# A change to a kernel

A Trainium2 kernel in raw Bass. Each change is traced through the code before it is run; then its result is given, and at the end why.

## The inputs

From the reference program:

~~~python
D_MODEL = 1024
BATCH = 1
SEQ = 512
DEPTH = 2
DEC_BATCH = 8
DEC_SEQ = 16
PAST_LEN = 512
CHUNK = 64
Q_BLOCK = 128
MIX_DIM = D_MODEL
D_FF = 2816
FFN_RES = 0.5
EPS = 1e-6
MLA_HEADS = 8
MLA_NOPE = 64
MLA_ROPE = 32
MLA_V = 64
MLA_Q_LORA = 256
MLA_KV_LORA = 128
ROPE_THETA = 10000.0
MLA_SCALE = (MLA_NOPE + MLA_ROPE) ** -0.5
ML_HEADS = 4
ML_DK = 64
ML_DV = 64
ML_CONV = 4
HG_HEADS = 4
HG_DK = 64
HG_DV = 64
SPLIT_SIZES = (MLA_Q_LORA, MLA_KV_LORA, MLA_ROPE,
               2 * ML_HEADS * ML_DK, ML_HEADS * ML_DV, ML_HEADS * ML_DV, ML_HEADS, ML_HEADS,
               HG_HEADS * HG_DK, HG_HEADS * HG_DK, HG_HEADS * HG_DV, HG_HEADS * HG_DV)
IN_DIM = sum(SPLIT_SIZES)
kernel_name = 'hybrid_stream_mla_mlstm_hgrn2_step'
~~~

The reference program's inputs, by name, type and shape:

~~~text
x_prompt: float32 [1, 512, 1024]
x_sample: float32 [8, 16, 1024]
cache_ckv: float32 [2, 8, 512, 128]
cache_kpe: float32 [2, 8, 512, 32]
state_mlstm_c: float32 [2, 8, 4, 64, 64]
state_mlstm_n: float32 [2, 8, 4, 64]
state_mlstm_m: float32 [2, 8, 4]
state_mlstm_conv: float32 [2, 8, 3, 512]
state_hgrn: float32 [2, 8, 4, 64, 64]
ln_gains: float32 [2, 6, 1024]
w_ffn_in: float32 [2, 2, 1024, 5632]
w_ffn_out: float32 [2, 2, 2816, 1024]
w_in: float32 [2, 1024, 2472]
w_out: float32 [2, 1024, 1024]
mla_q_norm: float32 [2, 256]
mla_kv_norm: float32 [2, 128]
mla_w_uq: float32 [2, 256, 768]
mla_w_uk: float32 [2, 128, 8, 64]
mla_w_uv: float32 [2, 128, 8, 64]
ml_conv_w: float32 [2, 4, 512]
ml_conv_b: float32 [2, 512]
ml_gate_bias: float32 [2, 2, 4]
hg_lb_raw: float32 [2, 256]
hg_norm: float32 [2, 64]
~~~

## The kernel

This version passes the check below. Parts that the changes do not touch are left out, as marked.

~~~python
from contextlib import ExitStack
import numpy as np
import concourse.bass as bass
from concourse import mybir
F32 = mybir.dt.float32
F32R = mybir.dt.float32r
U8 = mybir.dt.uint8
ACT = mybir.ActivationFunctionType
ALU = mybir.AluOpType
AX_X = mybir.AxisListType.X
P = 128
LAYERS, D, DFF = 2, 1024, 2816
TP, NSEQ, TS = 512, 8, 16
# ... lines 14 to 21 left out
H, NOPE, ROPE, QL, KVL = 8, 64, 32, 256, 128
# ... lines 23 to 83 left out
LEVEL_STEPS = [(n, tuple(range(t, min(t + 2, PT_ if n < 3 else TILES))))
# ... lines 85 to 120 left out
    def __init__(self, sem, per_layer, credit=0):
        self.sem, self.per_layer, self.credit = sem, per_layer, credit
    def nth(self, l, k):
        return self.sem, l * self.per_layer + (k + 1 + self.credit)
class Step:
    def __init__(self, event, k):
        self.event, self.sem, self.k = event, event.sem, k
    def nth(self, l, k):
        return self.event.nth(l, self.k + k)
class Chain:
    def __init__(self, eng, sem):
        self.eng, self.sem, self.n = eng, sem, 0
# ... lines 133 to 136 left out
def encoder(nc, A, O):
# ... lines 138 to 149 left out
    Y = tile(ctx, "y", [P, KD, T])
# ... lines 151 to 197 left out
    PS = ctx.enter_context(nc.psum_tensor("ps", [P, 8, 512], F32))
# ... lines 199 to 239 left out
    HF = tile(s_hg, "hf", [P, 2, T])
# ... lines 241 to 265 left out
    KDF = tile(s_ho, "kdf", [P, 2, T])
# ... lines 267 to 327 left out
    BC, KK = HF, Y[:, 6:8, :]
# ... lines 329 to 368 left out
    NT = H * PT_
    s_ps, nm_sb, exp_sb = event("s_ps", NT), event("nm_sb", NT), event("exp_sb", NT)
    t_ps, pt_sb = event("t_ps", NT), event("pt_sb", NT)
    pv_ps = event("pv_ps", NT // 2)
# ... lines 373 to 377 left out
    sp_sb, spt_ps, spt_sb = event("sp_sb", NSEQ), event("spt_ps", NSEQ), event("spt_sb", NSEQ)
    spv_ps, ol_sb = event("spv_ps", NSEQ), event("ol_sb", NSEQ)
# ... lines 380 to 402 left out
    NLV = len(LEVEL_STEPS)
    lv_ps, lv_sb = event("lv_ps", NLV), event("lv_sb", NLV)
    kd_sb, qe_sb, hmsk_sb = event("kd_sb", 2), event("qe_sb", 2), event("hmsk_sb", 1)
# ... lines 406 to 473 left out
    def _(sp):
# ... lines 475 to 518 left out
        def mixers(l):
# ... lines 520 to 534 left out
            sp.wait_ge(*lv_sb.nth(l, NLV - 1))
# ... lines 536 to 594 left out
    def _(pe):
# ... lines 596 to 903 left out
        def level_step(l, m):
# ... lines 905 to 910 left out
            if m:
                pe.wait_ge(*lv_sb.nth(l, m - 1))
            w = P // 2 if n < NLEV - 1 else P
            for i, t in enumerate(tiles):
                cut = slice(t * P, (t + 1) * P)
                for h in range(MH):
# ... lines 917 to 919 left out
                    else:
                        k_, q_ = KK[rows, h // 2, cut], HQ[rows, h // 2, cut]
# ... lines 922 to 952 left out
                pe.wait_ge(*q_ready.nth(l, 2 * h + 1))
                pe.wait_ge(*qk_sb.nth(l, 2 * h + 1))
                pe.wait_ge(*kt_sb.nth(l, h))
                if h == 0:
                    pe.wait_ge(*kt_rope.nth(l, 0))
            if n >= 2:
                pe.wait_ge(*exp_sb.nth(l, n - 2))
            pe.matmul(PS[:, 3 + n % 2, 0:(i + 1) * P], QT[:, h % 2, i * P:(i + 1) * P],
                      KT[:, h % 2, 0:(i + 1) * P], start=True, stop=True).then_inc(s_ps.sem, 1)
        def attend_transpose(l, n):
            h, i = divmod(n, PT_)
            pe.wait_ge(*exp_sb.nth(l, n))
            if n:
                pe.wait_ge(*pt_sb.nth(l, n - 1))
            for k in range(i + 1):
                mm = pe.transpose(PS[:, 5, k * P:(k + 1) * P], PB[:, n % 2, k * P:(k + 1) * P], IDENT[:, :])
            mm.then_inc(t_ps.sem, 1)
        def attend_values(l, n):
            h, i = divmod(n, PT_)
            pe.wait_ge(*pt_sb.nth(l, n))
            if i == 0 and h > 1:
                pe.wait_ge(*o_sb.nth(l, h // 2 - 1))
            for k in range(i + 1):
                for e in range(2):
                    mm = pe.matmul(PS[64 * e:64 * e + 64, 6, i * P:(i + 1) * P],
                                   VM[:, k, (h - 1 + e) * 64:(h + e) * 64], weights_of(h - 1 + e, i)[:, k * P:(k + 1) * P],
                                   start=k == 0, stop=k == i, skip_group_check=True)
            mm.then_inc(pv_ps.sem, 1)
        def pair_rows(l, pair):
            pe.wait_ge(*rs_sb.nth(l, pair))
            pe.wait_ge(*kt_sb.nth(l, min(2 * pair + 3, H - 1)))
            for i in range(PT_):
                for e in range(2):
                    mm = pe.matmul(PS[64 * e:64 * e + 64, 7, i * P:(i + 1) * P], RS[:, i, e:e + 1].broadcast_to([P, 64]),
                                   IDENT[:, :], start=True, stop=True)
            mm.then_inc(rb_ps.sem, 1)
        def gate_columns(l):
            pe.wait_ge(*ge_sb.nth(l, 0))
            pe.wait_ge(ml_in, (l + 1) * 64)
            pe.wait_ge(*ql_sb.nth(l, H - 1))
            pe.wait_ge(*q_ready.nth(l, 2 * H - 1))
            pe.wait_ge(*qk_sb.nth(l, 2 * H - 1))
            held(pe)
            for t in range(TILES):
                pe.transpose(psf[:, t * P:(t + 1) * P], G3[:, t * P:(t + 1) * P], IDENT[:, :])
            for g in range(2):
                mm = pe.matmul(PS[:, 1, 256 + g * 12:256 + (g + 1) * 12], SELG[0:MH, g, :], WIE[:, :],
                               start=True, stop=True)
            mm.then_inc(gt_ps.sem, 1)
        def stream_keys(l, b):
            c = b % CBUF
            pe.wait_ge(cache_in[c], (l * CACHE_TURNS[c] + (b // CBUF + 1)) * 32)
            if b:
                pe.wait_ge(*ct_sb.nth(l, b - 1))
            for k in range(4):
                pe.transpose(PS[:, 0, k * P:(k + 1) * P], CC[c][:, k, :], IDENT[:, :])
        def stream_rope_keys(l, b):
            for k in range(4):
                mm = pe.transpose(PS[0:ROPE, 1, k * P:(k + 1) * P], CK[b % CBUF][:, k, :], IDENT[:, :])
            mm.then_inc(ct_ps.sem, 1)
        def stream_scores(l, b):
            pe.wait_ge(*ct_sb.nth(l, b))
            if b:
                pe.wait_ge(*sexp_sb.nth(l, b - 1))
            ql = QLAT[:, b, :, :].rearrange("c h t -> c (h t)")
            qp = QPE[:, b, :, :].rearrange("c h t -> c (h t)")
            qn = QPE[0:ROPE, b, :, :].rearrange("c h t -> c (h t)")
            pe.matmul(PS[:, 4, :], ql, CT[:, b % 2, :], start=True, stop=False)
            pe.matmul(PS[:, 4, :], qp, KPT[:, b % 2, 0:PAST], start=False, stop=True)
            pe.matmul(PS[:, 5, 0:TS], ql, CKVT[:, TP + b * TS:TP + (b + 1) * TS], start=True, stop=False)
            pe.matmul(PS[:, 5, 0:TS], qn, KN[:, b * TS:(b + 1) * TS], start=False, stop=True)\
                .then_inc(ss_ps.sem, 1)
        def stream_transpose(l, b):
            if b:
                pe.wait_ge(*spt_sb.nth(l, b - 1))
            pe.wait_ge(*sp_sb.nth(l, b))
            if b >= 2:
                pe.wait_ge(*ol_sb.nth(l, b - 2))
            for k in range(4):
                pe.transpose(PS[:, 2, k * P:(k + 1) * P], SP[:, b % 2, k * P:(k + 1) * P], IDENT[:, :])
# ... lines 1033 to 1038 stand in the diff
                               start=k == 0, stop=k == 4)
            mm.then_inc(spv_ps.sem, 1)
        def mla(l):
            mla_prep(l)
            attend_scores(l, 0)
            attend_scores(l, 1)
            pe.wait_ge(*cn_sb.nth(l, 0))
            head_queries(l, 1, 0)
            head_latents(l, 0)
            attend_transpose(l, 0)
            for n in range(NT):
                h, i = divmod(n, PT_)
                if i == 1 and h + 1 < H:
                    head_queries(l, h + 1, 1)
                if n + 2 < NT:
                    attend_scores(l, n + 2)
                if i == 0 and h % 2 and h + 1 < H:
                    pair_keys(l, h // 2 + 1)
                if i == 2 and h + 2 < H:
                    head_queries(l, h + 2, 0)
                if i == 3 and h + 1 < H:
                    head_latents(l, h + 1)
                if n + 1 < NT:
                    attend_transpose(l, n + 1)
                if n % 8 == 2 and n > 8:
                    pair_rows(l, n // 8 - 1)
                if n == NT - 3:
                    gate_columns(l)
                if n == NT - 1:
                    pe.wait_ge(*gt_sb.nth(l, 0))
                    stream_keys(l, 0)
                    stream_rope_keys(l, 0)
                if h % 2:
                    attend_values(l, n)
            pair_rows(l, H // 2 - 1)
            pe.wait_ge(*exp_sb.nth(l, NT - 1))
            held(pe)
            spin(PS[:, 4, :], 2)
            pe.wait_ge(*kn_sb.nth(l, 0))
            pe.wait_ge(*pn_zero.nth(l, 1))
            stream_scores(l, 0)
            pe.wait_ge(*o_sb.nth(l, H // 2 - 1))
            level_step(l, 0)
            stream_keys(l, 1)
            stream_rope_keys(l, 1)
            level_step(l, 1)
            stream_transpose(l, 0)
            stream_scores(l, 1)
            level_step(l, 2)
            m = 3
            for b in range(NSEQ):
                if b + 2 < NSEQ:
                    stream_keys(l, b + 2)
                    stream_rope_keys(l, b + 2)
                level_step(l, m)
                if b + 1 < NSEQ:
# ... lines 1095 to 1113 stand in the diff
                if t:
                    pe.wait_ge(*wexp_sb.nth(l, t - 1))
                else:
                    pe.wait_ge(*mr_sb.nth(l, 0))
                mask = MASKR[:, t // PT_, :].unsqueeze(1).broadcast_to([P, MH, P])
                pe.matmul(PS[:, 0, :], IDR[:, :], mask, start=True, stop=False, skip_group_check=True)
                for h in range(MH):
                    mm = pe.matmul(PS[:, 0, h * P:(h + 1) * P], SEL[:, h, :], UB[:, 1, cut],
                                   start=False, stop=True, skip_group_check=True)
                mm.then_inc(nb_ps.sem, 1)
                if t == 0:
                    pe.wait_ge(*csilu_sb.nth(l, 1))
                    pe.wait_ge(*spt_sb.nth(l, NSEQ - 1))
                else:
                    pe.wait_ge(*wt_sb.nth(l, t - 1))
                    pe.wait_ge(*kw_sb.nth(l, t - 1))
                    if t >= 2:
                        pe.wait_ge(*qg_sb.nth(l, t - 2))
                for h in range(MH):
                    rows = slice(64 * (h % 2), 64 * (h % 2) + 64)
                    pe.matmul(PS[:, 1 + h % 2, h // 2 * P:h // 2 * P + P], QKC[rows, 2 + h // 2, cut],
                              QKC[rows, h // 2, cut], start=True, stop=True)
                for g in range(2):
                    pe.transpose(PS[:, 1, 256 + g * P:256 + (g + 1) * P], QKC[:, 2 + g, cut], IDENT[:, :])
                    if t:
                        pe.matmul(PS[:, 2, 256 + g * P:256 + (g + 1) * P], SELG[:, g, :], UB[:, 0, cut],
                                  start=True, stop=True)
                if t:
                    pe.wait_ge(*kdt_sb.nth(l, t - 1))
                else:
                    pe.wait_ge(*kd_sb.nth(l, 1))
                    pe.wait_ge(*mla_done.nth(l, 0))
                for g in range(2):
                    mm = pe.transpose(PS[:, 3, g * P:(g + 1) * P], KDF[:, g, cut], IDENT[:, :])
                mm.then_inc(mk_ps.sem, 1)
            def mlstm_out(t):
                cut = slice(t * P, (t + 1) * P)
                if t:
                    pe.wait_ge(*hm_sb.nth(l, t - 1))
                    pe.wait_ge(*qg_sb.nth(l, t - 1))
                if 0 < t < PT_:
                    pe.wait_ge(*cst_sb.nth(l, t - 1))
                    for g in range(2):
                        pe.matmul(PS[:, 5, g * 130:(g + 1) * 130], QG[:, g, cut], CST[:, g, :],
                                  start=g == 0, stop=False, skip_group_check=True)
                if t == PT_:
                    pe.wait_ge(*qm_sb.nth(l, 0))
                    pe.wait_ge(ml_st, (l + 1) * 128)
                    for i in range(4):
                        own = slice(32 * i, 32 * i + 32)
                        for g in range(2):
                            for b in range(2):
                                pe.matmul(PS[own, 5, g * 130:(g + 1) * 130], QM[:, g, b, own], CSS[:, g, 2 * i + b, :],
                                          start=g == 0 and b == 0, stop=False, skip_group_check=True)
                pe.wait_ge(*wt_sb.nth(l, t))
                for h in range(MH):
                    mm = pe.matmul(PS[:, 5, h * AUG:(h + 1) * AUG], WT[:, t % 2, h, :], VA[:, t, h, :],
                                   start=t == 0 and h == 0, stop=True, skip_group_check=True)
                mm.then_inc(mo_ps.sem, 1)
            def mlstm_update(t):
                pe.wait_ge(*kw_sb.nth(l, t))
                if t:
                    pe.wait_ge(*cst_sb.nth(l, t - 1))
                kw = KW[:, t % 2, :, :].rearrange("p h d -> p (h d)")
                for g in range(2):
                    mm = pe.matmul(PS[:, 6, g * 130:(g + 1) * 130], kw[:, g * P:(g + 1) * P],
                                   VA[:, t, 2 * g:2 * g + 2, :], start=True, stop=True)
                mm.then_inc(upd_ps.sem, 1)
            def sample_mlstm_update():
                pe.wait_ge(*kw_sb.nth(l, PT_))
                pe.wait_ge(*kdt_sb.nth(l, PT_))
                pe.wait_ge(*msk_sb.nth(l, 0))
                kw = KW[:, PT_ % 2, :, :].rearrange("p h d -> p (h d)")
                for h in range(MH):
                    row = 64 * (h % 2)
                    for k in range(2):
                        mm = pe.matmul(PS[row:row + 64, 2 * (h // 2) + k, 0:4 * AUG], kw[:, h * DK:(h + 1) * DK],
                                       VMSK[:, 4 * k:4 * k + 4, h * AUG:(h + 1) * AUG], start=True, stop=True)
                mm.then_inc(csu_ps.sem, 1)
            def hgrn_out(t):
# ... lines 1194 to 1206 left out
                if 0 < t < PT_:
                    pe.wait_ge(*qe_sb.nth(l, 1))
# ... lines 1209 to 1304 left out
    def _(act):
# ... lines 1306 to 1554 left out
        def proj(l):
            for n in range(PROJ_UNITS):
# ... lines 1557 to 1584 left out
                if n == 3:
                    act.wait_ge(*zs_sb.nth(l, 0))
                    run(KK, KK, ACT.Exp).then_inc(zk_sb.sem, 1)
# ... lines 1588 to 1591 left out
        def mla(l):
# ... lines 1593 to 1677 left out
            for n in range(NT):
# ... lines 1679 to 1683 left out
                if n + 1 < NT:
# ... lines 1685 to 1687 left out
                if n + 2 < NT:
# ... lines 1689 to 1706 left out
                if n == NT - 3:
# ... lines 1708 to 1733 left out
            for b in range(NSEQ):
# ... lines 1735 to 1749 left out
                if b == 5:
                    act.wait_ge(*kd_sb.nth(l, 0))
                    run(KDF[:, :, :], KDF[:, :, :], ACT.Exp)
                    run(EBL[:, :, 0:PT_], BC[:, :, ENDS_P], ACT.Exp)
                    run(EBL[:, :, PT_:12], BC[:, :, ENDS_S], ACT.Exp).then_inc(qe_sb.sem, 1)
# ... lines 1755 to 1868 left out
    def _(dve):
        chain = Chain(dve, dve_chain)
        V = nc.vector
# ... lines 1872 to 2157 left out
        def hgrn_log_sigmoids(l):
# ... lines 2159 to 2161 left out
            V.tensor_tensor(KK, ZL, HF[:, :, :], ALU.subtract).then_inc(zs_sb.sem, 1)
# ... lines 2163 to 2258 left out
        def mla(l):
# ... lines 2260 to 2281 left out
            def level(m):
# ... lines 2283 to 2286 left out
                else:
                    dve.wait_ge(*lv_sb.nth(l, m - 1))
# ... lines 2289 to 2302 left out
                ins.then_inc(lv_sb.sem, 1)
            zf, ab = R[0:MH, :], GB[0:MH, 1, :]
            lf, bc, a2, li, a = UB[0:MH, 0, :], UB[0:MH, 1, :], UB[0:MH, 0, :], GB[0:MH, 0, :], G3[0:MH, :]
            g, mt = R[0:MH, :], GB[0:MH, 0, :]
            def gate_magnitude():
                dve.wait_ge(*ga_sb.nth(l, 0))
                V.scalar_tensor_tensor(out=ab, in0=zf, scalar=-1.0, in1=zf, op0=ALU.mult, op1=ALU.max)\
                    .then_inc(gab_sb.sem, 1)
            def gate_forget():
                dve.wait_ge(*gl_sb.nth(l, 0))
                dve.wait_ge(level_in, (l + 1) * 64)
                chain.link(V.scalar_tensor_tensor(out=lf, in0=zf, scalar=0.0, in1=ab, op0=ALU.min,
                                                  op1=ALU.subtract))
            def gate_sums():
                chain.link(V.tensor_tensor_scan(bc, GOING[:, :], lf, 0.0, ALU.mult, ALU.add))
            def gate_sources():
                dve.wait_ge(*ml_zero.nth(l, 0))
                chain.link(V.tensor_tensor(a, li, bc, ALU.subtract))
                V.tensor_copy(a2, a)
            def gate_starts():
                dve.wait_ge(hg_in, l * 80 + 16)
                V.tensor_copy(DROP[:, P:TP:P], UB[0:MH, 1, P - 1:TP - 1:P])
                V.memset(MPV[:, 0:1], 0.0)
                chain.link(V.tensor_copy(MPV[:, PT_:12], M0[:, :]))
                chain.link(V.tensor_tensor(UB[0:MH, 0, TP:T:TS], G3[0:MH, TP:T:TS], M0[:, :], ALU.max))
            def gate_maxima():
                chain.link(V.tensor_tensor_scan(g, DROP, a2, 0.0, ALU.add, ALU.max))
            def gate_ends():
                V.tensor_copy(GE[:, 0:PT_], R[0:MH, ENDS_P])
                V.tensor_copy(GE[:, PT_:12], R[0:MH, ENDS_S])
                chain.link(V.tensor_tensor(mt, bc, g, ALU.add))
                chain.link(V.tensor_copy(MPV[:, 1:PT_], GB[0:MH, 0, P - 1:TP - 1:P]))
            GATE_CUTS = ((slice(0, TP), 0, PT_, P), (slice(TP, T), PT_, 12, TS))
            def gate_starts_exponents():
                for cut, n0, n1, w in GATE_CUTS:
                    rows = lambda ap: ap.rearrange("h (n t) -> h n t", t=w)
                    V.tensor_tensor(rows(UB[0:MH, 0, cut]), spread(MPV[:, n0:n1], w), rows(R[0:MH, cut]), ALU.subtract)
            def gate_ends_exponents():
                for cut, n0, n1, w in GATE_CUTS:
                    rows = lambda ap: ap.rearrange("h (n t) -> h n t", t=w)
                    V.tensor_tensor(rows(GB[0:MH, 1, cut]), rows(G3[0:MH, cut]), spread(GE[:, n0:n1], w), ALU.subtract)
            def gate_negative():
                V.tensor_scalar(UB[0:MH, 1, :], g, -1.0, None, ALU.mult).then_inc(gd_sb.sem, 1)
            for half in range(2):
                rotated(0, half)
            V.tensor_copy(CNT[:, :, :].rearrange("p c (b r) -> p c b r", r=3), EXTS[:, :, :, TS:TS + 3])\
                .then_inc(cnt_sb.sem, 1)
            for t in range(PT_):
                dve.wait_ge(*v_ps.nth(l, t))
                V.tensor_copy(VM[:, t, :], PS[:, 3 + t, :]).then_inc(v_sb.sem, 1)
            dve.wait_ge(*cs_ps.nth(l, 0))
            held(dve)
            V.tensor_copy(EXTS[:, :, :, 0:3],
                          PS[:, 7, 0:96].rearrange("p (c b r) -> p c b r", c=4, r=3)).then_inc(ext_sb.sem, 1)
            for n in range(NT):
                if n in (4, 6):
                    scaled(l, n // 2 - 2)
                if n == 5:
                    gate_magnitude()
                if n == 8:
                    gate_forget()
                if n == 9:
                    gate_sums()
                if n == 10:
                    gate_sources()
                if n == 11:
                    gate_starts()
                if n == 12:
                    gate_maxima()
                if n == 13:
                    gate_ends()
                if n == 14:
                    gate_starts_exponents()
                if n == 15:
                    gate_ends_exponents()
                if n == 16:
                    gate_negative()
                if n % PT_ == PT_ - 1 and n // PT_ + 1 < H:
                    rotated(n // PT_ + 1, 1)
                maximum(n)
                if n % PT_ == 0 and n // PT_ + 1 < H:
                    rotated(n // PT_ + 1, 0)
                if n % 8 == 1 and n > 8:
# ... lines 2386 to 2392 stand in the diff
            pair_output(H // 2 - 1)
            def stream_maximum(b):
                dve.wait_ge(*ss_ps.nth(l, b))
                V.reduce_max(MX[:, b % 2, 1:2], psf[:, 4 * 512:4 * 512 + PAST + TS], AX_X, negate=True)\
                    .then_inc(snm_sb.sem, 1)
            def stream_output(b):
                dve.wait_ge(*spv_ps.nth(l, b))
                V.tensor_copy(OLAT[:, :, b * TS:(b + 1) * TS],
                              latent_out().rearrange("p (h t) -> p h t", t=TS)).then_inc(ol_sb.sem, 1)
            dve.wait_ge(*pn_zero.nth(l, 2))
            def stream_normalise(b):
                dve.wait_ge(*sexp_sb.nth(l, b))
                chain.link(V.reciprocal(MX[:, b % 2, 3:4], MX[:, b % 2, 2:3]))
                V.tensor_scalar(PNEW[:, b, b * TS:(b + 1) * TS], SP[:, b % 2, PAST:PAST + TS], MX[:, b % 2, 3:4],
                                None, ALU.mult)
                V.tensor_scalar(SP[:, b % 2, 0:PAST], SP[:, b % 2, 0:PAST], MX[:, b % 2, 3:4], None, ALU.mult)\
                    .then_inc(sp_sb.sem, 1)
            stream_maximum(0)
            level(0)
            stream_normalise(0)
            level(1)
            stream_maximum(1)
            level(2)
            stream_normalise(1)
            scaled(l, 2)
            m = 3
            for b in range(NSEQ):
# ... lines 2420 to 2438 stand in the diff
            gate = HGG[:, :, :, :].rearrange("p t h v -> p (t h) v")
            V.tensor_tensor(gate, gate, over(HGN[:, l, :], TILES * MH), ALU.mult)
        def scaled(l, n):
            dve.wait_ge(*he_sb.nth(l, n))
            if n == 0:
                dve.wait_ge(*kk_sb.nth(l, 0))
            if n >= 2:
                dve.wait_ge(*lv_ps.nth(l, level_end(n - 2) - 1))
            left, right = halves_of(LEVELS[n])
            q, e = QKL[n % 2], DD[n % 2]
            V.tensor_tensor(left(q), left(KK), left(e), ALU.mult)
            V.tensor_tensor(right(q), right(HQ), right(e), ALU.mult).then_inc(hq_sb.sem, 1)
        def recurrent(l):
            dve.wait_ge(*gt_sb.nth(l, 0))
            def weights(t):
                dve.wait_ge(*wexp_sb.nth(l, t))
                dve.wait_ge(*mk_ps.nth(l, t))
                if t >= 2:
                    dve.wait_ge(*mo_ps.nth(l, t - 2))
                for e in range(2):
                    ins = V.scalar_tensor_tensor(out=WT[:, t % 2, e:4:2, :],
                                                 in0=PS[:, 1 + e, 0:256].rearrange("p (g t) -> p g t", t=P),
                                                 scalar=DK ** -0.5, in1=DARG[:, e:4:2, :],
                                                 op0=ALU.mult, op1=ALU.mult)
                ins.then_inc(wt_sb.sem, 1)
                if t >= 2:
                    dve.wait_ge(*upd_ps.nth(l, t - 2))
                V.scalar_tensor_tensor(out=KW[:, t % 2, :, :],
                                       in0=PS[:, 1, 256:512].rearrange("p (h d) -> p h d", d=DK),
                                       scalar=DK ** -0.5, in1=spread(GT[:, t, 96:100], DK),
                                       op0=ALU.mult, op1=ALU.mult).then_inc(kw_sb.sem, 1)
                if t:
                    cut = slice(t * P, (t + 1) * P)
                    V.tensor_tensor(QG[:, :, cut], PS[:, 2, 256:512].rearrange("p (g t) -> p g t", t=P),
                                    QKC[:, 0:2, cut], ALU.mult).then_inc(qg_sb.sem, 1)
            def mlstm_out(t):
                dve.wait_ge(*mo_ps.nth(l, t))
                ni = PS[:, 5, 0:260].rearrange("p (h a) -> p h a", a=AUG)
                chain.link(V.scalar_tensor_tensor(out=DEN[:, 0, :], in0=ni[:, :, DK], scalar=-1.0,
                                                  in1=GT[:, t, 64:68], op0=ALU.mult, op1=ALU.max))
                chain.link(V.tensor_tensor(DEN[:, 0, :], DEN[:, 0, :], ni[:, :, DK], ALU.max))
                chain.link(V.reciprocal(DEN[:, 1, :], DEN[:, 0, :]))
                if t >= 2:
                    dve.wait_ge(*ot2_ps.nth(l, t - 2))
                hm = HM[:, t % 2, :]
                chain.link(V.tensor_tensor(hm.rearrange("p (h v) -> p h v", v=DK), ni[:, :, 0:DK],
                                           spread(DEN[:, 1, :], DK), ALU.mult))
                V.tensor_tensor(hm, hm, OG[:, t, :], ALU.mult).then_inc(hm_sb.sem, 1)
            def mlstm_state(t):
                dve.wait_ge(*upd_ps.nth(l, t))
                if t == 0:
                    dve.wait_ge(*cs_zero.nth(l, 0))
                for h in range(MH):
                    rows, cols = slice(64 * (h % 2), 64 * (h % 2) + 64), slice(AUG * (h % 2), AUG * (h % 2) + AUG)
                    ins = V.scalar_tensor_tensor(out=CST[rows, h // 2, cols], in0=CST[rows, h // 2, cols],
                                                 scalar=DGB[rows, h // 2, t:t + 1],
                                                 in1=PS[rows, 6, h * AUG:(h + 1) * AUG],
                                                 op0=ALU.mult, op1=ALU.add)
                ins.then_inc(cst_sb.sem, 1)
            def hgrn_squares(t):
                dve.wait_ge(*hsq_sb.nth(l, t))
                V.reduce_sum(ORM[:, 0, :], OSQ[:, :, :], AX_X).then_inc(hrs_sb.sem, 1)
            def hgrn_state(t):
                for h in range(MH):
                    rows, cols = slice(64 * (h % 2), 64 * (h % 2) + 64), slice(DK * (h % 2), DK * (h % 2) + DK)
                    ins = V.scalar_tensor_tensor(out=ST[rows, h // 2, cols], in0=ST[rows, h // 2, cols],
                                                 scalar=EBL[rows, h // 2, t:t + 1],
                                                 in1=PS[rows, 4, 256 + h * DK:256 + (h + 1) * DK],
                                                 op0=ALU.mult, op1=ALU.add)
                ins.then_inc(st_sb.sem, 1)
            def hgrn_out(t):
                dve.wait_ge(*hr_sb.nth(l, t))
                if t >= 2:
                    dve.wait_ge(*ot2_ps.nth(l, t - 2))
                oo = OO[:, t % 2, :, :]
                chain.link(V.tensor_tensor(oo, HOUT.rearrange("p (h v) -> p h v", v=DK),
                                           spread(ORM[:, 1, :], DK), ALU.mult))
                V.tensor_tensor(oo, oo, HGG[:, t, :, :], ALU.mult).then_inc(oo_sb.sem, 1)
            weights(0)
            for t in range(PT_):
# ... lines 2519 to 2600 left out
        V.scalar_tensor_tensor(out=HB[:, 1, 0:4].rearrange("p (a b) -> p a b", b=2), in0=LB[:, 0:2, :], scalar=0.0,
                               in1=LB[:, 2:4, :], op0=ALU.min, op1=ALU.subtract).then_inc(dve_setup, 1)
# ... lines 2603 to 2617 left out
    def _(pool):
        chain = Chain(pool, pool_chain)
        G = nc.gpsimd
        def low_h(l, j, h, k):
            pool.wait_ge(*hh_ready.nth(l, h))
            held(pool)
            G.tensor_tensor(HL[:, k, :], UB[:, j, :], HH[:, k, :].bitcast(F32), ALU.subtract).then_inc(hl_ready.sem, 1)
# ... lines 2625 to 2629 left out
        def sum_y(l, stage):
            if stage == 1:
                pool.wait_ge(*sq_ready.nth(l, SQ_POST[stage]))
                held(pool)
                G.memset(SY, 0.0).then_inc(sq_added.sem, 1)
            def add(k, cut, done, squares):
# ... lines 2636 to 2638 left out
                G.tensor_tensor(SY[:, cut], SY[:, cut], GB[:, k % 2, cut], ALU.add).then_inc(sq_added.sem, 1)
# ... lines 2640 to 2655 left out
        def mla(l):
# ... lines 2657 to 2662 left out
            G.memset(KPER[0:NOPE, :], 0.0).then_inc(kper_zero.sem, 1)
            pool.wait_ge(*r_ready.nth(l, 3))
            load(mla_in, UB[:, 1, 0:P + ROPE], A["c_swap"])
            load(mla_in, ROPET, A["c_rope"])
            pool.wait_ge(*zk_sb.nth(l, 0))
            held(pool)
            for g in range(2):
                ins = G.tensor_scalar(KK[:, g, :], KK[:, g, :], HB[:, l, 4 + g:5 + g], None, ALU.mult)
            ins.then_inc(kk_sb.sem, 1)
            def cache(b):
                c = b % CBUF
                load(cache_in[c], CC[c], A["cache_ckv"][l, b].rearrange("(k p) c -> p k c", p=P))
                load(cache_in[c], CK[c], A["cache_kpe"][l, b].rearrange("(k p) c -> p k c", p=P))
            pool.wait_ge(drained, unit(l, PROJ, 0, 6) + 3)
            held(pool)
            G.memset(EXTP[:, :, 0:3], 0.0)
            G.memset(VA[:, :, :, DK:AUG], 1.0).then_inc(ext_zero.sem, 1)
            pool.wait_ge(*bc_sb.nth(l, 0))
            for b in range(2):
                cache(b)
            pool.wait_ge(unit_done, unit(l, PROJ, 0, 9) + 3)
            held(pool)
            pool.wait_ge(*kpe_ready.nth(l, 0))
            pool.wait_ge(*kk_sb.nth(l, 0))
            pool.wait_ge(*ext_zero.nth(l, 0))
            for j in range(2):
                ins = G.tensor_copy(KT[NOPE:P, j, :], KPER[NOPE:P, 0:TP])
            ins.then_inc(kt_rope.sem, 1)
            pool.wait_ge(*kt_rope.nth(l, 0))
            held(pool)
            distances(l, 0)
            distances(l, 1)
            pool.wait_ge(*hd_sb.nth(l, 1))
            pool.wait_ge(*kt_rope.nth(l, 0))
            held(pool)
            G.memset(G3[:, :], 0.0).then_inc(ml_zero.sem, 1)
            G.memset(ATB[:, 0:AT_HALF, :], 0.0).then_inc(ml_zero.sem, 1)
            pool.wait_ge(*cn_sb.nth(l, 0))
            held(pool)
            pool.dma_start(O["p_conv"][l, 0], Y[0:3, 2, 0:512]).then_inc(cn_stored, 16)
            pool.dma_start(O["s_conv"][l].rearrange("b r n -> (b r) n"), Y[0:24, 3, 0:512]).then_inc(cn_stored, 16)
            pool.wait_ge(*ml_zero.nth(l, 1))
            pool.wait_ge(*tok_sb.nth(l, 0))
            ktok = R[:, 0:TILES * ROPE].rearrange("p (t c) -> p t c", c=ROPE)
            store(O["p_ckv"][l, 0].rearrange("(t p) c -> p t c", p=P), CTOK[:, 0:PT_, :])
            store(O["s_ckv"][l].rearrange("b t c -> (b t) c"), CTOK[:, PT_, :])
            store(O["p_kpe"][l, 0].rearrange("(t p) c -> p t c", p=P), ktok[:, 0:PT_, :])
            store(O["s_kpe"][l].rearrange("b t c -> (b t) c"), ktok[:, PT_, :])
            for h in (2, 4):
                pool.wait_ge(*qk_sb.nth(l, 2 * h + 1))
                held(pool)
                distances(l, h // 2 + 1)
                for c in range(4):
                    tap_of(l, h // 2, c)
            for c in range(4):
                tap_of(l, 3, c)
            pool.wait_ge(*hd_sb.nth(l, 3))
            held(pool)
            G.memset(QPE[ROPE:64, :, :, :], 0.0).then_inc(pn_zero.sem, 1)
            G.memset(QPE[64:P, :, :, :], 0.0).then_inc(pn_zero.sem, 1)
            pool.wait_ge(*gd_sb.nth(l, 0))
            store(O["p_m"][l, 0].rearrange("(h a) -> h a", a=1), GB[0:MH, 0, TP - 1:TP])
            store(O["s_m"][l].rearrange("b (h a) -> h b a", a=1), GB[0:MH, 0, ENDS_S].unsqueeze(2))
            pool.wait_ge(*pv_ps.nth(l, NT // 2 - 1))
            pool.wait_ge(*pn_zero.nth(l, 1))
            held(pool)
            G.memset(ATB[:, AT_HALF:2 * AT_HALF, :], 0.0).then_inc(ml_zero.sem, 1)
            G.memset(PNEW[:, :, :], 0.0).then_inc(pn_zero.sem, 1)
            cache(2)
            for b in range(3, NSEQ):
                if b >= CBUF:
                    if b <= CBUF + 2:
                        pool.wait_ge(*hq_sb.nth(l, b - 2))
                        held(pool)
                        distances(l, b)
                    pool.wait_ge(*spv_ps.nth(l, b - CBUF))
                cache(b)
            pool.wait_ge(*conv_sb.nth(l, 1))
            pool.wait_ge(*hq_sb.nth(l, 6))
            held(pool)
            G.memset(ST[:, :, :], 0.0)
            for cut, w in ((slice(0, TP), P), (slice(TP, T), TS)):
                b = BC[:, :, cut].rearrange("p g (n t) -> p g n t", t=w)
# ... lines 2746 to 2751 stand in the diff
                pool.wait_ge(*ga_sb.nth(l, 0))
            w = gain(l, G_CW + 4 * tap + c)
            G.tensor_scalar(TAP[:, 0:TP], EXTP[:, c, tap:tap + TP], w, None, ALU.mult)
            chain.link(G.tensor_scalar(TAP[:, TP:T].rearrange("p (b t) -> p b t", t=TS), EXTS[:, c, :, tap:tap + TS], w, None,
                                       ALU.mult))
            ins = G.tensor_tensor(QKC[:, c, :], QKC[:, c, :], TAP, ALU.add)
            if tap == 3 and c >= 2:
                ins.then_inc(conv_sb.sem, 1)
                pool.wait_ge(*conv_sb.nth(l, c - 2))
            else:
                chain.link(ins)
        def distances(l, n):
            h = LEVELS[n]
            if n >= 2:
                pool.wait_ge(*hq_sb.nth(l, n - 2))
            left, right = halves_of(h)
            lb, rb = left(BC), right(BC)
            ref = lb[..., h - 1:h].broadcast_to(list(lb.shape))
            G.tensor_tensor(left(DD[n % 2]), ref, lb, ALU.subtract)
            G.tensor_tensor(right(DD[n % 2]), rb, ref, ALU.subtract).then_inc(hd_sb.sem, 1)
        def recurrent(l):
            def masked(out, of):
                for b in range(2):
                    ins = G.tensor_copy(out[:, :, b, :].rearrange("p g (i q t) -> p g i q t", q=2, t=TS)[:, :, :, b, :],
                                  of[:, :, TP:T].rearrange("p g (i q t) -> p g i q t", q=2, t=TS)[:, :, :, b, :])
                return ins
            def of_streams(out, of):
                for b in range(NSEQ):
                    ins = G.tensor_scalar(out[:, b, :], of, OWN[:, b:b + 1], None, ALU.mult)
                return ins
            pool.wait_ge(*uo_ps.nth(l, 0))
            held(pool)
            G.memset(SS[:, :, :, :], 0.0).then_inc(ss_zero.sem, 1)
            pool.wait_ge(*qe_sb.nth(l, 1))
            held(pool)
            G.memset(CST[:, :, :], 0.0).then_inc(cs_zero.sem, 1)
            G.memset(CSS[:, :, :, :], 0.0).then_inc(cs_zero.sem, 1)
            G.memset(QM2[:, :, :, :], 0.0)
            chain.link(G.memset(QM[:, :, :, :], 0.0))
            masked(QM2, QE)
            of_streams(IM, HI[:, PT_, :, :].rearrange("p h v -> p (h v)")).then_inc(hmsk_sb.sem, 1)
            of_streams(VMSK, VA[:, PT_, :, :].rearrange("p h a -> p (h a)")).then_inc(msk_sb.sem, 1)
            pool.wait_ge(*qg_sb.nth(l, TILES - 2))
            held(pool)
            masked(QM, QG).then_inc(qm_sb.sem, 1)
            pool.wait_ge(*st_sb.nth(l, PT_ - 1))
            for h, rows, g, c in blocks_of(ST, DK):
                store(O["p_hgrn"][l, 0, h], ST[rows, g, c:c + DK])
            pool.wait_ge(*ho_ps.nth(l, PT_))
            held(pool)
            for g in range(2):
                for b in range(NSEQ):
                    ins = G.tensor_scalar(SS[:, g, b, :], SS[:, g, b, :], EBL[:, g, PT_ + b:PT_ + b + 1], None, ALU.mult)
            ins.then_inc(sd_sb.sem, 1)
            pool.wait_ge(*st_sb.nth(l, PT_))
            for h, rows, g, c in blocks_of(SS, DK):
                store(O["s_hgrn"][l, :, h].rearrange("b d v -> d b v"), SS[rows, g, :, c:c + DK])
        pool.sem_inc(hl_ready.sem, CREDIT)
        pool.sem_inc(sq_added.sem, 1)
        for l in range(LAYERS):
            ffn(l, 0, FFN0)
            mla(l)
            recurrent(l)
            sum_y(l, 1)
            pool.wait_ge(stored, (l + 1) * (16 * LAYER_STORES))
            ffn(l, 1, FFN1)
    ctx.close()
_INS = ['x_prompt', 'x_sample', 'cache_ckv', 'cache_kpe', 'state_mlstm_c', 'state_mlstm_n', 'state_mlstm_m',
        'state_mlstm_conv', 'state_hgrn', 'ln_gains', 'w_ffn_in', 'w_ffn_out', 'w_in', 'w_out',
        'mla_q_norm', 'mla_kv_norm', 'mla_w_uq', 'mla_w_uk', 'mla_w_uv', 'ml_conv_w', 'ml_conv_b',
        'ml_gate_bias', 'hg_lb_raw', 'hg_norm']
_OUT_NAMES = ['y_prompt', 'y_sample', 'p_ckv', 'p_kpe', 'p_c', 'p_n', 'p_m', 'p_conv', 'p_hgrn',
              's_ckv', 's_kpe', 's_c', 's_n', 's_m', 's_conv', 's_hgrn']
def _states(b, t):
    return [(LAYERS, b, t, KVL), (LAYERS, b, t, ROPE), (LAYERS, b, MH, DK, DK), (LAYERS, b, MH, DK),
            (LAYERS, b, MH), (LAYERS, b, 3, 2 * MH * DK), (LAYERS, b, MH, DK, DK)]
_OUTS = [((1, TP, D), 'float32'), ((NSEQ, TS, D), 'float32')] + \
    [(s, 'float32') for s in _states(1, TP) + _states(NSEQ, TS)]
def kernel(**inputs):
    import numpy as _np
# ... lines 2832 to 2845 left out
~~~

## The check

Each version is built for the chip and then run in the instruction-level simulator with its race detector on. The run must end, and the outputs must be finite and agree with the reference within bounds. A version can fail by a data race, a semaphore race, a deadlock, NaN or inf, wrong values, a read of memory that it has not written, or a refusal by the build. The simulator fills memory that was never written with NaN and refuses most reads of bytes that still belong to an earlier tile.

## Change 1, to the kernel above

~~~diff
--- before.py
+++ after.py
@@ -1033,6 +1033,8 @@
             pe.transpose(PS[:, 3, 0:P], PNEW[:, b, :], IDENT[:, :]).then_inc(spt_ps.sem, 1)
         def stream_values(l, b):
             pe.wait_ge(*spt_sb.nth(l, min(b + 1, NSEQ - 1)))
+            if b == NSEQ - 1:
+                pe.wait_ge(*ol_sb.nth(l, b - 1))
             for k in range(5):
                 keys = CC[b % CBUF][:, k, :] if k < 4 else CTOK[:, PT_, :]
                 mm = pe.matmul(latent_out(), keys, SPT[:, b % 2, k * P:(k + 1) * P],
@@ -1095,19 +1097,22 @@
                     stream_transpose(l, b + 1)
                 if b + 2 < NSEQ:
                     stream_scores(l, b + 2)
+                if b == NSEQ - 1:
+                    stream_values(l, b)
                 level_step(l, m + 1)
-                stream_values(l, b)
+                if b < NSEQ - 1:
+                    stream_values(l, b)
                 m += 2
                 if b in THIRD:
                     level_step(l, m)
                     m += 1
-            pe.wait_ge(*lv_sb.nth(l, NLV - 1))
             pe.wait_ge(*ol_sb.nth(l, NSEQ - 1))
             for h in range(H):
                 row = 64 * (h % 2)
                 mm = pe.matmul(PS[row:row + 64, 3, (h // 2) * P:(h // 2 + 1) * P], WUV[:, h * 64:(h + 1) * 64],
                                OLAT[:, h, :], start=True, stop=True)
             mm.then_inc(uo_ps.sem, 1)
+            pe.wait_ge(*lv_sb.nth(l, NLV - 1))
         def recurrent(l):
             def front(t):
                 cut = slice(t * P, (t + 1) * P)
@@ -2386,7 +2391,7 @@
                     inverse_sums(n // 8 - 1)
                 if n % 8 == 4 and n > 8:
                     pair_output(n // 8 - 1)
-                if n == NT - 3:
+                if n == 2:
                     V.memset(KPT[ROPE:64, :, 0:PAST], 0.0)
                     V.memset(KPT[64:P, :, 0:PAST], 0.0)
             inverse_sums(H // 2 - 1)
@@ -2420,19 +2425,19 @@
                 level(m)
                 if b + 2 < NSEQ:
                     stream_maximum(b + 2)
+                if b == NSEQ - 1:
+                    stream_output(b)
                 level(m + 1)
                 if b + 2 < NSEQ:
                     stream_normalise(b + 2)
-                stream_output(b)
+                if b < NSEQ - 1:
+                    stream_output(b)
                 m += 2
                 if b in THIRD:
                     level(m)
                     m += 1
                 if b < NLEV - 4:
                     scaled(l, b + 3)
-                if b == 6:
-                    dve.wait_ge(*qe_sb.nth(l, 0))
-                    V.tensor_tensor(KDF[:, :, :], KDF[:, :, :], KK[:, :, :], ALU.mult).then_inc(kd_sb.sem, 1)
             dve.wait_ge(*qe_sb.nth(l, 0))
             V.tensor_tensor(QE[:, :, :], QE[:, :, :], HQ[:, :, :], ALU.mult).then_inc(qe_sb.sem, 1)
             dve.wait_ge(*proj_sb.nth(l, 1))
@@ -2746,6 +2751,8 @@
                 ins = G.tensor_tensor(KDF[:, :, cut].rearrange("p g (n t) -> p g n t", t=w),
                                       b[..., w - 1:w].broadcast_to(list(b.shape)), b, ALU.subtract)
             ins.then_inc(kd_sb.sem, 1)
+            pool.wait_ge(*qe_sb.nth(l, 0))
+            G.tensor_tensor(KDF[:, :, :], KDF[:, :, :], KK[:, :, :], ALU.mult).then_inc(kd_sb.sem, 1)
         def tap_of(l, tap, c):
             pool.wait_ge(*tap_sb.nth(l, c))
             if tap == 1 and c == 0:
~~~

### Trace

1. Hunks in order.
 - `stream_values` gains a PE wait on `ol_sb.nth(l, 6)` when b = 7.
 - In the PE loop at b = 7, `stream_values` moves ahead of `level_step(l, m + 1)`. The wait on `lv_sb.nth(l, NLV - 1)` moves from before the `WUV` matmuls (bank 3) to after `uo_ps`.
 - The DVE memsets of `KPT[ROPE:64]` and `KPT[64:P]` move from n = NT - 3 to n = 2.
 - On DVE at b = 7, `stream_output` moves ahead of `level(m + 1)`. The `KDF *= KK` product leaves DVE at b = 6, with its wait on `qe_sb`.
 - Pool gains that product after the `KDF` subtraction, with a wait on `qe_sb.nth(l, 0)` and the increment of `kd_sb`.

2. Trip counts. NT = 8 * 4 = 32 and NSEQ = 8. `hq_sb` index 6 is awaited, and `scaled` runs at 0, 1, 2 and then b + 3 for `b < NLEV - 4`. This fits NLEV = 8: levels 0 to 2 give 2 steps each, and 3 to 7 give 3 each, so NLV = 21. The PE loop does 3 + 16 plus the trips in `THIRD`. DVE issues `level` in the same number and order.

3. Does the earlier `stream_values(7)` overwrite `latent_out()` before DVE has read request 6? For b = 3, `stream_transpose(l, 4)` waits `ol_sb.nth(l, 2)` before `stream_values(3)`, which covers the reuse. At b = 7 there is no `stream_transpose(8)`. The remaining `level_step(l, m)` waits only for a level that DVE issues before `stream_output(6)`, so it would not cover it. In the old order, `level_step(l, m + 1)` waited on the b = 7 `level(m)`, after `stream_output(6)`. The added `pe.wait_ge(*ol_sb.nth(l, b - 1))` supplies exactly this: value 7 in layer 0, 15 in layer 1.

4. Do the operands exist for the earlier call? `pe.wait_ge(*spt_sb.nth(l, min(b + 1, NSEQ - 1)))` gives spt 7, from a transpose that PE issued at b = 6. The ACT copy lines are left out, but nothing moved in them.

5. Does the last trip lock? PE: `level_step(m)`, values 7, `level_step(m + 1)`. DVE: `level(m)`, `stream_output(7)` on `spv_ps` 7, `level(m + 1)`. PE needs ol 6, which DVE finishes in trip 6. DVE then needs spv 7, issued before the level step that needs `lv_sb` of m. Every wait points to an earlier place in the other queue, so there is no cycle among these lines.

6. The `WUV` matmuls now run without the last level's copy. They write `PS[row:row + 64, 3, ...]`. Can DVE be reading bank 3 then? `level_step` bank lines are left out. `level_step(0)` comes after `o_sb` of the last pair, which frees banks 6 and 7. A step of two tiles by four heads by 128 is 1024 fp32, two banks, which fits those. Streaming occupies 0 to 5: keys in 0, 1; transposes in 2, 3; scores in 4, 5. The other uses of bank 3 are the `SPT` source, closed by spt 7, and possibly `latent_out`, closed by `ol_sb.nth(l, NSEQ - 1)`, which stays. The Trainium skill, on the PSUM page, makes the collision a matter of bank and quadrant, so a level copy in 6 or 7 does not disturb bank 3.

7. Who leaned on `uo_ps` implying the last level? Pool: `pool.wait_ge(*uo_ps.nth(l, 0))`, then `G.memset(SS...)`. PE issues every level step before the `WUV` matmuls, and matmuls complete in program order, so PE's level reads are finished. Only DVE's last level copy may be running. Its operands are on left-out lines, and no printed line puts `SS` over them. `CST` and `CSS` are cleared only after `qe_sb.nth(l, 1)`, which DVE raises after that copy. `front(0)` still follows the moved `lv_sb` wait.

8. The Pool product. `qe_sb` receives one increment from ACT at b = 5 and one from DVE after the loop. DVE retains `dve.wait_ge(*qe_sb.nth(l, 0))` before its own, so the value l * 2 + 1 is met only by ACT's. ACT first waits `kd_sb.nth(l, 0)`, which Pool's subtraction raises before Pool waits. Thus Pool 1, ACT, Pool 2: no cycle. The two `kd_sb` increments, now both Pool's, are ordered by that handshake. All cache loads that ACT and PE need for b = 0 to 7 were issued by Pool earlier, so its stall starves nobody in the printed lines.

9. Data of the product. `KDF` comes from ACT's Exp, with `qe_sb` on the third ACT instruction; the ACT queue is strict FIFO. `KK` was last written by Pool's gate scaling long before. PE also reads `KK` in the last level, and two reads do not conflict. Both operands are SBUF, and Pool already subtracts into `KDF` and scales `KK`; no PSUM is touched. The readers in `front(0)` wait `pe.wait_ge(*kd_sb.nth(l, 1))`.

10. Could a later writer of `Y[:, 6:8]` outrun Pool's read? Formerly the read preceded the last levels on DVE, so a load gated by `sp.wait_ge(*lv_sb.nth(l, NLV - 1))` was safe. What SP loads after it is left out. No printed line aims it at `KK`. Work downstream of `front(0)` is ordered through `kd_sb` 1.

11. The `KPT` clear at n = 2. Earlier placement cannot weaken the readers: `stream_scores(0)` still follows `exp_sb` NT - 1, which depends on later DVE maxima. Does it overwrite something live? Clearing each layer and the slice `0:PAST` suggest that `KPT` shares memory with a wider buffer, whose declaration is left out. At n = 2 DVE has passed the scores of item 2, the `v_ps` waits and `cs_ps`, so PE is past the projection. If it lies on Y's chunks 2 and 3, the convolution stores read partitions 0 to 23 only, while the memsets begin at 32. A buffer live between n = 2 and n = 29 could give a race or wrong values, but no printed line shows one.

12. Weighing. The reuse of `latent_out` is closed by the new `ol_sb` wait, bank 3 by `ol_sb` 7 and spt 7, and the Pool product by the `qe_sb`/`kd_sb` handshake. The riskiest new access is the early `KPT` memset. Its readers are closed by `pe.wait_ge(*exp_sb.nth(l, NT - 1))`, but its earlier tenant rests on left-out lines. A data race there, or at the SP load, is the main alternative. The forecast is a pass.

Verdict before the run: it passes the check (chance of passing: 68 in 100).

### Result

The version passed the check. It also gave the right result on a Trainium2 chip.

## Why change 1 passed

A near version failed with a data race:

~~~text
PsumBankConflict: PSUM bank conflict (core 0): PE WRITE(ps) and the earlier DVE READ(ps) both use PSUM bank 3, partitions 0-31, and nothing orders them: the earlier instruction is DVE instruction #739 and engine PE is only synchronized with DVE instructions through #738.
Prior Instruction I-21621 : DVE TensorCopy wait:S[spv_ps]>=7 out=[dt.float32@olat_set+96:[[1024, 128], [128, 8], [1, 16]]] in=[dt.float32@ps_set+1792:[[4096, 128], [1, 128]]]  update:S[ol_sb]++1
[cut]
~~~

From that version to this one:

~~~diff
--- before.py
+++ after.py
@@ -1034,4 +1034,6 @@
         def stream_values(l, b):
             pe.wait_ge(*spt_sb.nth(l, min(b + 1, NSEQ - 1)))
+            if b == NSEQ - 1:
+                pe.wait_ge(*ol_sb.nth(l, b - 1))
             for k in range(5):
                 keys = CC[b % CBUF][:, k, :] if k < 4 else CTOK[:, PT_, :]
~~~

The weakest place is the b = 7 trip, where hunk 2 puts `stream_values(l, b)` ahead of `level_step(l, m + 1)`. In the old order that level step waited on `lv_sb` from DVE's b = 7 `level(m)`, issued after `stream_output(6)`, so PE could not rewrite `latent_out()` while request 6 was being copied. For earlier trips `stream_transpose` supplies the cover through `pe.wait_ge(*ol_sb.nth(l, b - 2))`; at b = 7 no further transpose follows. Hunk 1 closes the gap with `pe.wait_ge(*ol_sb.nth(l, b - 1))`, index 6.

The near version lacks just those two lines. The named read waits `S[spv_ps]>=7`, raises `ol_sb` and writes `olat_set+96`, that is 6 * 16: `stream_output(6)` in layer 0. Its source offset 1792 = 3 * 512 + 256 is bank 3. PE was ordered only through DVE #738, one short of #739. The PE instruction is cut from the message; it is likely the first matmul of `stream_values(7)`.

The rule comes from the PSUM skill page and the message: two engines must be ordered on a bank and quadrant, and a collision raises an error on trn2. The near version on a chip: not run.

The trace in hindsight. The forecast was right. Step 3 decided it: it found that the last `level_step(l, m)` would not cover `stream_output(6)` and that the added wait does; the near version's message confirms the first, and the pass of the version that differs from it only in that wait confirms the second. Step 3 silently took 6 to be outside `THIRD`, a left-out line; the message, with PE synchronised only through #738, supports that. Step 6 rested on unseen `level_step` banks and wrote "possibly `latent_out`" of bank 3; the offset 1792 settles the latter. Step 2 inferred NLEV = 8. Steps 10 and 11 left races open on unseen lines: the simulator run met none, and the chip run gave the right result.

To carry over. When a matmul that reuses a PSUM region is moved ahead of another step on its queue, list the waits inside that step, and check whether one of them was the only thing ordering the region's previous reader on the last trip.
